# A change to a kernel

A Trainium2 kernel in Tile. Each change is traced through the code before it is run; then its result is given, and at the end why.

## The inputs

From the reference program:

~~~python
D_MODEL = 1024
BATCH = 1
SEQ = 1024
DEPTH = 1
HYENA_WIDTH = D_MODEL // 2
ATTN_WIDTH = D_MODEL - HYENA_WIDTH
ATTN_HEAD_DIM = 64
ATTN_HEADS = ATTN_WIDTH // (2 * ATTN_HEAD_DIM)
IN_WIDTH = 3 * HYENA_WIDTH + 3 * ATTN_WIDTH
FILTER_EMB_DIM = 33
FILTER_ORDER = 64
FILTER_TARGET = 1e-2
FILTER_FAST_DECAY_PCT = 0.3
FILTER_SLOW_DECAY_PCT = 1.5
D_FF = 4 * D_MODEL
ROPE_THETA = 10000.0
Q_BLOCK = 128
NORM_EPS = 1e-6
SUBLN_EPS = 1e-5
kernel_name = 'hybrid_hyena_diffattn_encoder_block'
F32 = jnp.float32
_first_inputs = setup_inputs
_narrow_inputs = setup_inputs
~~~

The reference program's inputs, by name, type and shape:

~~~text
x: float32 [1, 1024, 1024]
attn_pre_gain: float32 [1, 1024]
attn_post_gain: float32 [1, 1024]
w_in: float32 [1, 1024, 3072]
conv_w: float32 [1, 3, 1536]
conv_b: float32 [1, 1536]
filt_w1: float32 [1, 33, 64]
filt_b1: float32 [1, 64]
filt_w2: float32 [1, 64, 64]
filt_b2: float32 [1, 64]
filt_w3: float32 [1, 64, 64]
filt_b3: float32 [1, 64]
filt_w4: float32 [1, 64, 1024]
filt_freq: float32 [1, 64]
filt_bias: float32 [1, 512]
lam_q1: float32 [1, 64]
lam_k1: float32 [1, 64]
lam_q2: float32 [1, 64]
lam_k2: float32 [1, 64]
subln_gain: float32 [1, 128]
w_out: float32 [1, 1024, 1024]
mlp_pre_gain: float32 [1, 1024]
mlp_post_gain: float32 [1, 1024]
w_up: float32 [1, 1024, 4096]
w_down: float32 [1, 4096, 1024]
~~~

## The kernel

This version passes the check below. Parts that the changes do not touch are left out, as marked.

~~~python
import math
from contextlib import ExitStack
import concourse.bass as bass
import concourse.tile as tile
from concourse import mybir
from concourse.masks import make_identity
from concourse._compat import with_exitstack
F32 = mybir.dt.float32
F32R = mybir.dt.float32r
I32 = mybir.dt.int32
AF = mybir.ActivationFunctionType
ALU = mybir.AluOpType
AX = mybir.AxisListType
PSUM = bass.MemoryType.PSUM
P = 128
D = 1024
L = 1024
KT = D // P
HW = 512
NH = 4
DH = 64
NF = 32
EPS = 1e-6
SUB_EPS = 1e-5
DEPTH = 1
MIX0 = (0,)
MIX = (1, 2)
HP = 100
ORDER = (4, 8, "mlp", 5, 9, "s0", 6, 10, "s1", 7, 11)
LAG = 2
STK = 2
SPLIT = 0
VSTEP = {i: (2 * i, 2 * i + 1) for i in range(4)}
PSTEP = (6, 8, 10, 12, 14, 16, 18, 20)
LAG2 = 4
LAM_INIT = 0.8 - 0.6 * math.exp(0.0)
MAGIC = 12582912.0
PI_LO = 3.1415925
# ... lines 39 to 42 left out
def encoder_block(ctx, tc, a, out):
    nc = tc.nc
    mm = nc.tensor.matmul
    act = nc.scalar.activation
    V = nc.vector
    G = nc.gpsimd
    cp = ctx.enter_context(tc.tile_pool(name="cp", bufs=1))
    sm = ctx.enter_context(tc.tile_pool(name="sm", bufs=4))
    S = ctx.enter_context(tc.tile_pool(name="S", bufs=1))
    psum = {}
    def psum_phase(n, **bufs):
        if "ctx" in psum:
            psum["ctx"].__exit__(None, None, None)
        psum["ctx"] = tc.tile_pool(name=f"ps{n}", bufs=1, space=PSUM, reuse_waits="tile")
        psum["pool"] = psum["ctx"].__enter__()
        psum["bufs"] = bufs
    psum_phase(0, b2=2, b1=4)
    NBUF = {"A": 32, "B": 12, "W": 6, "T": 8, "U": 6}
    def slot(tag, shape, dt, name):
        return S.tile(shape, dt, tag=tag, bufs=NBUF[tag], name=name)
    def bank(name, tag="b1"):
        return psum["pool"].tile([P, 512], F32, tag=tag, bufs=psum["bufs"][tag], name=name)
    def bank2(name):
        return psum["pool"].tile([P, 1024], F32, tag="b2", bufs=psum["bufs"]["b2"], name=name)
    def f32(t):
        return t.bitcast(F32)
    def rsqrt(v, n, name):
        r = sm.tile([P, n], F32, tag="rs_r", name=name + "_r")
        h = sm.tile([P, n], F32, tag="rs_h", name=name + "_h")
        t = sm.tile([P, n], F32, tag="rs_t", name=name + "_t")
        V.tensor_scalar(out=r.bitcast(I32), in0=v.bitcast(I32), scalar1=-0.5, scalar2=1597463007.0,
                        op0=ALU.mult, op1=ALU.add)
        V.tensor_scalar(out=h, in0=v, scalar1=-0.5, scalar2=None, op0=ALU.mult)
        for _ in range(3):
            V.tensor_tensor(out=t, in0=r, in1=r, op=ALU.mult)
            V.tensor_tensor(out=t, in0=t, in1=h, op=ALU.mult)
            V.scalar_tensor_tensor(out=r, in0=t, scalar=1.5, in1=r, op0=ALU.add, op1=ALU.mult)
        return r
    def mean_rstd(ssq, n, name):
        v = sm.tile([P, n], F32, tag="rs_v", name=name + "_v")
        r = sm.tile([P, n], F32, tag="rs_r", name=name + "_r")
        t = sm.tile([P, n], F32, tag="rs_t", name=name + "_t")
        act(out=t, in_=ssq, func=AF.Sqrt, scale=1.0 / D, bias=eps_t)
        V.tensor_scalar(out=v, in0=ssq, scalar1=-0.5 / D, scalar2=-0.5 * EPS, op0=ALU.mult, op1=ALU.add)
        V.reciprocal(out=r, in_=t)
        if n == 1:
            V.scalar_tensor_tensor(out=t, in0=r, scalar=v, in1=r, op0=ALU.mult, op1=ALU.mult)
        else:
            V.tensor_tensor(out=t, in0=r, in1=r, op=ALU.mult)
            V.tensor_tensor(out=t, in0=t, in1=v, op=ALU.mult)
        V.scalar_tensor_tensor(out=r, in0=t, scalar=1.5, in1=r, op0=ALU.add, op1=ALU.mult)
        return r
    eps_t = cp.tile([P, 1], F32, name="eps_t")
    V.memset(eps_t, EPS)
    warm = cp.tile([P, 1], F32, name="warm")
    act(out=warm, in_=eps_t, func=AF.Sqrt)
    ident = cp.tile([P, P], F32, name="ident")
    make_identity(nc, ident)
    ones = cp.tile([P, 1], F32, name="ones")
    V.memset(ones, 1.0)
# ... lines 103 to 105 left out
    def load_x(i):
        xt = slot("T", [P, D], F32, f"x{i}")
        nc.sync.dma_start(out=xt, in_=xv[i // 2, i % 2])
        xs.append(xt)
    for i in range(4):
        load_x(i)
# ... lines 112 to 115 left out
    def load_rows():
        nc.sync.dma_start(out=rows[8:44], in_=a["conv_w"].rearrange("o w (k p) -> (o w k) p", p=P))
        nc.sync.dma_start(out=rows[44:56], in_=a["conv_b"].rearrange("o (k p) -> (o k) p", p=P))
        nc.sync.dma_start(out=rows[56:57], in_=a["subln_gain"])
        for n, nm in enumerate(("filt_b1", "filt_b2", "filt_b3", "filt_freq")):
            nc.sync.dma_start(out=rows[57 + n:58 + n].rearrange("o (g f) -> o g f", g=2),
                              in_=a[nm].rearrange("(o g) f -> o g f", g=1).broadcast_to([1, 2, 64]))
    cols = cp.tile([P, 64], F32, name="cols")
    sub8 = cp.tile([P, 1], F32, name="sub8")
    gcols = cp.tile([P, 8], F32, name="gcols")
    def load_cols(t, to):
        n = t.shape[0]
        colp = bank("colp")
        nc.tensor.transpose(out=colp[:, 0:n], in_=t, identity=ident[0:n, 0:n])
        V.tensor_copy(out=to, in_=colp[:, 0:n])
    def pre_gain(k):
        return gcols[:, k:k + 1]
    def conv_w(w, c):
        return cols[:, 8 + w * 12 + c:9 + w * 12 + c]
    def conv_b(c):
        return cols[:, 44 + c:45 + c]
    def col_raw(w, c, name, tag="W"):
        raw = slot(tag, [P, KT, P], F32, name + "_raw")
        nc.sync.dma_start(out=raw, in_=w.rearrange("(k p) n -> p k n", p=P)[:, :, c * P:(c + 1) * P])
        return raw
    def col_split(raw, name, tag="W"):
        return col_split_as(raw, name, tag, [P, KT, P])
    def col_split_as(raw, name, tag, shape):
        hi = slot(tag, shape, F32R, name + "_hi")
        act(out=hi, in_=raw, func=AF.Copy)
        lo = slot(tag, shape, F32R, name + "_lo")
        G.tensor_tensor(out=lo, in0=raw, in1=f32(hi), op=ALU.subtract)
        return hi, lo
    def col_weights(w, c, name, tag="W"):
        return col_split(col_raw(w, c, name, tag), name, tag)
    wcols = {}
    pj = {}
    def project_k(c, hf, k):
        if c not in pj:
            if c not in wcols:
                wcols[c] = col_weights(a["w_in"][0], c, f"wi{c}")
            pj[c] = bank2(f"pj{c}")
        hi, lo = wcols[c]
        for n, (w, s) in enumerate(((hi, 0), (hi, 1), (lo, 0))):
            mm(out=pj[c][:, hf * 512:hf * 512 + 512], lhsT=w[:, k, :], rhs=hT[k][s][hf],
               start=(k == 0 and n == 0), stop=(k == KT - 1 and n == 2))
    def project(c):
        if c not in pj:
            for hf in range(2):
                for k in range(KT):
                    project_k(c, hf, k)
        return pj[c]
    hT = [[[None, None] for _ in range(2)] for _ in range(KT)]
    ssq = cp.tile([P, 8], F32, name="ssq")
    xn = {}
    def square(i):
        xn[i] = slot("U" if i < 4 else "B", [P, D], F32, f"xn{i}")
        act(out=xn[i], in_=xs[i], func=AF.Square, accum_out=ssq[:, i:i + 1])
    def normalize(i0, n):
        r = mean_rstd(ssq[:, i0:i0 + n], n, f"n1_{i0}")
        for i in range(n):
            V.tensor_scalar(out=xn[i0 + i], in0=xs[i0 + i], scalar1=r[:, i:i + 1], scalar2=None, op0=ALU.mult)
    def norm_t(hf, k):
        tp = bank(f"n1t{hf}_{k}")
        for i in range(4):
            nc.tensor.transpose(out=tp[:, i * P:(i + 1) * P], in_=xn[4 * hf + i][:, k * P:(k + 1) * P], identity=ident)
        hi = slot("A", [P, 512], F32R, f"hT{k}_{hf}_0")
        lo = slot("A", [P, 512], F32R, f"hT{k}_{hf}_1")
        act(out=hi, in_=tp, func=AF.Identity, scale=pre_gain(k))
        V.scalar_tensor_tensor(out=lo, in0=tp, scalar=pre_gain(k), in1=f32(hi), op0=ALU.mult, op1=ALU.subtract)
        hT[k][0][hf], hT[k][1][hf] = hi, lo
    E = mybir.EngineType
    with tc.manual_schedule(engines={E.PE, E.Activation, E.DVE, E.Pool}):
# ... lines 189 to 199 left out
        wcols[4] = col_split(raws[4], "wi4")
# ... lines 201 to 227 left out
        wcols[9] = col_split(raws[9], "wi9", "B")
        for k in range(KT):
            project_k(8, 1, k)
    def short_conv(c, tag, name):
        pt = project(c)
        o = slot(tag, [P, L], F32, name)
        act(out=o, in_=pt, func=AF.Identity, scale=conv_w(1, c), bias=conv_b(c))
        for (w, od, id_, n) in ((0, 256, 0, 768), (0, 1, 768, 255), (2, 0, 256, 768), (2, 768, 1, 255)):
            V.scalar_tensor_tensor(out=o[:, od:od + n], in0=pt[:, id_:id_ + n], scalar=conv_w(w, c),
                                   in1=o[:, od:od + n], op0=ALU.mult, op1=ALU.add)
        return o
    g_dram = [[tc.dram_tile([P, 2, 512], F32, name=f"gd{u}_{m}") for m in range(2)] for u in range(4)]
    q_dram = [[tc.dram_tile([P, 2, 512], F32, name=f"pq{u}_{m}") for m in range(2)] for u in range(4)]
    fwd_cache = {}
    def load_fwd(kt, name):
        ts = []
        for j in range(4):
            t = slot("B", [P, 2, 2, 2, P], F32R, f"fw{name}{kt}_{j}")
            G.dma_start(out=t.rearrange("p a b c k -> p (a b c k)"), in_=a["c_fwd"][kt, j])
            ts.append(t)
        return ts
    def dft(pt, col, fw, cs, rhs):
        n = 0
        for rt in range(2):
            for (s, o) in ((0, 0), (0, 1), (1, 0)):
                mm(out=pt[:, col:col + 256], lhsT=fw[:, rt, cs, s, :], rhs=rhs(o, rt),
                   start=(n == 0), stop=(n == 5))
                n += 1
    def copy_bank(pt, name):
        t = slot("T", [P, 512], F32, name)
        nc.scalar.copy(out=t, in_=pt)
        return t
    def slots_of(b0, b2, b1, b3, o1, o3, name):
# ... lines 261 to 263 left out
        V.tensor_tensor(out=e[:, 0, :], in0=b0, in1=b2s, op=ALU.add)
        V.tensor_tensor(out=e[:, 1, :], in0=b0, in1=b2s, op=ALU.subtract)
        b3s = copy_bank(b3, f"b3{name}")
        V.tensor_tensor(out=o[:, 0, :], in0=b1, in1=b3s, op=ALU.add)
# ... lines 268 to 274 left out
        X = [slot("T", [P, 2, 512], F32, f"X{m}{name}") for m in range(2)]
# ... lines 276 to 279 left out
    def filter_mlp():
# ... lines 281 to 292 left out
        for n in range(3):
# ... lines 294 to 304 left out
            h = cp.tile([P, 512], F32, tag="gb2", name=f"h{n}") if n == 2 else slot("B", [P, 512], F32, f"h{n}")
            act(out=h, in_=ag, func=AF.Sin)
        h3 = h
        w4sd = cp.tile([P, 2, HW], F32, tag="gb1", name="w4sd")
        V.tensor_tensor(out=w4sd[:, 0, :], in0=w4[:, 0, :], in1=w4[:, 1, :], op=ALU.add)
        V.tensor_tensor(out=w4sd[:, 1, :], in0=w4[:, 0, :], in1=w4[:, 1, :], op=ALU.subtract)
        return h3, w4sd
    def filter_spectrum(hf):
# ... lines 313 to 334 left out
        for kt in range(2):
            fw = load_fwd(kt, f"g{hf}")
            def pair(j, cs, name):
                pt = bank(name)
                dft(pt, 0, fw[j], cs, lambda o, rt: hsd[j][o][:, rt, 0, :])
                dft(pt, 256, fw[j], 1 - cs, lambda o, rt: hsd[j][o][:, rt, 1, :])
                return pt
# ... lines 342 to 348 left out
            X = slots_of(b0, b2, b1, b3, o1, o3, nm)
            for m in range(2):
                nc.sync.dma_start(out=g_dram[2 * kt + hf][m], in_=X[m])
    def conv_unit(kt, hf, fw, uv):
        u = 2 * kt + hf
        c0 = hf * 256
        nm = f"u{hf}{kt}"
# ... lines 356 to 361 left out
        X = slots_of(bs[0], bs[2], bs[1], bs[3], None, None, nm)
        Y = []
# ... lines 364 to 379 left out
        V.tensor_tensor(out=ab[:, 0, :], in0=y0, in1=y1, op=ALU.add)
        V.tensor_tensor(out=ab[:, 1, :], in0=y2, in1=y3, op=ALU.add)
        V.tensor_tensor(out=df[:, 0, :], in0=y0, in1=y1, op=ALU.subtract)
        V.tensor_tensor(out=df[:, 1, 0:256], in0=y3[:, 256:512], in1=y2[:, 256:512], op=ALU.subtract)
        V.tensor_tensor(out=df[:, 1, 256:512], in0=y2[:, 0:256], in1=y3[:, 0:256], op=ALU.subtract)
# ... lines 385 to 417 left out
    def rotary(t, hd):
        pt = project(12 + 4 * t + hd)
        nm = f"r{t}{hd}"
# ... lines 421 to 426 left out
        V.tensor_tensor(out=x_, in0=x_, in1=rope[0], op=ALU.mult)
        V.tensor_tensor(out=y_, in0=y_, in1=rope[1], op=ALU.mult)
        V.tensor_tensor(out=x_, in0=x_, in1=y_, op=ALU.add)
        hi, lo = y_.bitcast(F32R), x_.bitcast(F32R)
        act(out=hi, in_=x_, func=AF.Copy)
        G.tensor_tensor(out=lo, in0=x_, in1=y_, op=ALU.subtract)
        nc.sync.dma_start(out=qk_dram[t][hd][0:4:3], in_=f32(hi))
        nc.sync.dma_start(out=qk_dram[t][hd][1:3], in_=f32(lo))
    fw = None
    for hd in range(NH):
        if hd % 2 == 0:
            fw = load_fwd(hd // 2, "u")
# ... lines 439 to 442 left out
    for c in range(4):
        o = short_conv(c, "U", f"x0_{c}")
        nc.sync.dma_start(out=x0_dram[c], in_=o)
    vv = {}
    def v_weights(pr):
        ws = []
        for kh in range(2):
            nm = f"wv{pr}{kh}"
            raw = slot("B", [P, 4, 256], F32, nm + "_raw")
            nc.sync.dma_start(out=raw, in_=a["w_in"][0].rearrange("(k p) n -> p k n", p=P)[:, 4 * kh:4 * kh + 4, 2560 + pr * 256:2816 + pr * 256])
            ws.append(col_split_as(raw, nm, "B", [P, 4, 256]))
        return ws
    def v_tile(pr, ws, i, pt, col):
        hf, q0 = i // 4, (i % 4) * P
        n = 0
        for k in range(KT):
            for (s, o) in ((0, 0), (1, 0), (0, 1)):
                mm(out=pt[:, col:col + 256], lhsT=hT[k][s][hf][:, q0:q0 + P], rhs=ws[k // 4][o][:, k % 4, :],
                   start=(n == 0), stop=(n == 3 * KT - 1))
                n += 1
    def v_split(pr, i, n, pt):
        if (pr, i // 4) not in vv:
            vv[pr, i // 4] = [slot("B", [P, 4, 256], F32R, f"v{pr}{i // 4}_{s}") for s in range(2)]
        dst = [t[:, i % 4:i % 4 + n, :].rearrange("p i e -> p (i e)") for t in vv[pr, i // 4]]
        act(out=dst[0], in_=pt[:, 0:256 * n], func=AF.Copy)
        V.tensor_tensor(out=dst[1], in0=pt[:, 0:256 * n], in1=f32(dst[0]), op=ALU.subtract)
    wv = [v_weights(0)]
    for i in range(0, 8, 2):
        pt = bank(f"v0_{i}")
        for e in range(2):
            v_tile(0, wv[0], i + e, pt, 256 * e)
        v_split(0, i, 2, pt)
    wv.append(v_weights(1))
    ycat = [[[None, None] for _ in range(2)] for _ in range(8)]
    def ycat_tile(c):
        for hf in range(2):
            for s in range(2):
                ycat[c][hf][s] = slot("A", [P, 512], F32R, f"yc{c}_{hf}{s}")
    inv = {}
    def inverse(j, hf):
        if hf == 0:
            for kt in range(2):
                t = slot("T", [P, 2, 2, 256], F32R, f"inv{j}{kt}")
                G.dma_start(out=t.rearrange("p s o r -> p (s o r)"), in_=a["c_inv"][kt, j])
                inv[j, kt] = t
        pqs = {}
        for kt in range(2):
            raw = slot("A", [P, 512], F32, f"pqr{j}{hf}{kt}")
            nc.sync.dma_start(out=raw, in_=q_dram[2 * kt + hf][j % 2][:, j // 2, :])
            hi = slot("A", [P, 512], F32R, f"pqh{hf}{kt}{j}")
            act(out=hi, in_=raw, func=AF.Copy)
            lo = slot("A", [P, 512], F32R, f"pql{hf}{kt}{j}")
            V.tensor_tensor(out=lo, in0=raw, in1=f32(hi), op=ALU.subtract)
            pqs[kt] = (hi, lo)
        xg = slot("A", [P, 2, 256], F32, f"xg{j}{hf}")
        for cc in range(2):
            nc.sync.dma_start(out=xg[:, cc], in_=x0_dram[2 * hf + cc][:, j * 256:j * 256 + 256])
        th, jj = j // 2, j % 2
        pt = bank(f"iv{hf}{j}", "x")
        for cc in range(2):
            n = 0
            for kt in range(2):
                for cs in range(2):
                    for (s, o) in ((0, 0), (0, 1), (1, 0)):
                        mm(out=pt[:, cc * 256:cc * 256 + 256],
                           lhsT=pqs[kt][s][:, cs * 256 + cc * P:cs * 256 + cc * P + P],
                           rhs=inv[j, kt][:, cs, o, :], start=(n == 0), stop=(n == 11))
                        n += 1
        for cc in range(2):
            c = 2 * hf + cc
            V.scalar_tensor_tensor(out=xg[:, cc, :], in0=pt[:, cc * 256:cc * 256 + 256], scalar=1.0 / 1024.0,
                                   in1=xg[:, cc, :], op0=ALU.mult, op1=ALU.mult)
            d0, d1 = (ycat[c][th][s][:, jj * 256:jj * 256 + 256] for s in range(2))
            act(out=d0, in_=xg[:, cc, :], func=AF.Copy)
            G.tensor_tensor(out=d1, in0=xg[:, cc, :], in1=f32(d0), op=ALU.subtract)
    lamv = slot("B", [P, 4, DH], F32, "lamv")
    for n, nm in enumerate(("lam_q1", "lam_k1", "lam_q2", "lam_k2")):
        nc.sync.dma_start(out=lamv[:, n, :], in_=a[nm].broadcast_to([P, DH]))
    lsum = cp.tile([P, 2], F32, name="lsum")
    lprod = slot("B", [P, 2, DH], F32, "lprod")
    for n in range(2):
        V.tensor_tensor(out=lprod[:, n, :], in0=lamv[:, 2 * n, :], in1=lamv[:, 2 * n + 1, :], op=ALU.mult)
    V.tensor_reduce(out=lsum, in_=lprod, axis=AX.X, op=ALU.add)
    lexp = cp.tile([P, 2], F32, name="lexp")
    act(out=lexp, in_=lsum, func=AF.Exp)
    nlam = cp.tile([P, 1], F32, name="nlam")
    V.tensor_tensor(out=nlam, in0=lexp[:, 1:2], in1=lexp[:, 0:1], op=ALU.subtract)
    V.tensor_scalar(out=nlam, in0=nlam, scalar1=LAM_INIT, scalar2=None, op0=ALU.subtract)
    stacks = {}
    def load_stacks(hd):
        even = hd % 2 == 0
        for c in range(2):
            q = slot("W" if even else "T", [P, L], F32R, f"stQ{hd}{c}")
            k = slot("W" if even else "B", [P, L], F32R, f"stK{hd}{c}")
            G.dma_start(out=q, in_=qk_dram[0][hd][2 * c:2 * c + 2])
            G.dma_start(out=k, in_=qk_dram[1][hd][3 * c:3 * c + 1].broadcast_to([2, DH, L]))
            stacks[hd, "Q", c], stacks[hd, "K", c] = q, k
        k = slot("W" if even else "B", [P, L], F32R, f"stk{hd}")
        G.dma_start(out=k, in_=qk_dram[1][hd][1:3])
        stacks[hd, "k"] = k
    soft = {}
    def scores(hd, qt):
        hf, q0 = qt // 4, (qt % 4) * P
        nm = f"{hd}_{qt}"
        if qt == 0:
            soft[hd, "r0"] = sm.tile([P, 8], F32, tag="r0s", name=f"r0s{hd}")
        r0 = soft[hd, "r0"][:, qt:qt + 1]
        nmax = sm.tile([P, 2], F32, tag="nmax", name="nm" + nm)
        r1 = sm.tile([P, 2], F32, tag="r1", name="r1" + nm)
        pp = []
        with tc.high_priority(offset=HP):
            for c in range(2):
                sp = bank2(f"s{c}_{nm}")
                for kh in range(2):
                    ks = slice(kh * 512, kh * 512 + 512)
                    qs = slice(hf * 512 + q0, hf * 512 + q0 + P)
                    mm(out=sp[:, ks], lhsT=stacks[hd, "Q", c][:, qs], rhs=stacks[hd, "K", c][:, ks], start=True, stop=False)
                    mm(out=sp[:, ks], lhsT=stacks[hd, "Q", c][64 * c:64 * c + 64, qs], rhs=stacks[hd, "k"][64 * c:64 * c + 64, ks],
                       start=False, stop=True)
                V.tensor_reduce(out=nmax[:, c:c + 1], in_=sp, axis=AX.X, op=ALU.max, negate=True)
                pc = slot("U", [P, L], F32, f"p{c}_{nm}")
                act(out=pc, in_=sp, func=AF.Exp, bias=nmax[:, c:c + 1], accum_out=r0 if c == 0 else r1[:, 0:1])
                pp.append(pc)
        V.reciprocal(out=r1[:, 1:2], in_=r1[:, 0:1])
        V.scalar_tensor_tensor(out=r1[:, 1:2], in0=r1[:, 1:2], scalar=nlam, in1=r0, op0=ALU.mult, op1=ALU.mult)
        soft[hd, qt] = (pp, r1)
    def mix(hd, qt):
        pp, r1 = soft[hd, qt]
        mode = MIX0[qt % len(MIX0)] if hd == 0 else MIX[qt % len(MIX)]
        if mode == 0:
            V.scalar_tensor_tensor(out=pp[0], in0=pp[1], scalar=r1[:, 1:2], in1=pp[0], op0=ALU.mult, op1=ALU.add)
        else:
            if mode == 1:
                act(out=pp[1], in_=pp[1], func=AF.Copy, scale=r1[:, 1:2])
            else:
                G.tensor_tensor(out=pp[1], in0=pp[1], in1=r1[:, 1:2].broadcast_to([P, L]), op=ALU.mult)
            G.tensor_tensor(out=pp[0], in0=pp[0], in1=pp[1], op=ALU.add)
    def weights_t(hd, qt):
        hf, qq, q2 = qt // 4, (qt // 2) % 2, qt % 2
        nm = f"{hd}_{qt}"
        pp, r1 = soft[hd, qt]
        if not SPLIT:
            mix(hd, qt)
        if qt % 2 == 0:
            soft[hd, "wt"] = [[slot("T", [P, 4, 256], F32R, f"wt{nm}{s}{g}") for s in range(2)] for g in range(2)]
        wt = soft[hd, "wt"]
        for g in range(2):
            tp = bank(f"wtp{nm}{g}", "t")
            for i in range(4):
                nc.tensor.transpose(out=tp[:, i * P:(i + 1) * P], in_=pp[0][:, (4 * g + i) * P:(4 * g + i + 1) * P], identity=ident)
            tv = tp.rearrange("p (i q) -> p i q", i=4)
            dst = [wt[g][s][:, :, q2 * P:q2 * P + P] for s in range(2)]
            act(out=dst[0], in_=tv, func=AF.Copy)
            V.tensor_tensor(out=dst[1], in0=tv, in1=f32(dst[0]), op=ALU.subtract)
        if q2 == 0:
            return
        if qt % 4 == 1:
            soft[hd, hf, "o"] = cp.tile([P, 2, 512], F32, tag=f"gb{1 + hf}", name=f"os{hd}{hf}")
        osb = soft[hd, hf, "o"]
        op = bank(f"o{hd}{hf}{qq}", "o")
        n = 0
        for k in range(8):
            for (s, o) in ((0, 0), (0, 1), (1, 0)):
                mm(out=op[:, 0:256], lhsT=vv[hd // 2, k // 4][s][:, k % 4, (hd % 2) * P:(hd % 2) * P + P], rhs=wt[k // 4][o][:, k % 4, :], start=(n == 0), stop=(n == 23))
                n += 1
        act(out=osb[:, 0, qq * 256:qq * 256 + 256], in_=op[:, 0:256], func=AF.Copy)
        act(out=osb[:, 1, qq * 256:qq * 256 + 256], in_=op[:, 0:256], func=AF.Square)
    def sublayer_norm(hd, halves):
        n = 4 * len(halves)
        nm = f"sl{hd}{halves[0]}"
        sp = bank("q" + nm, "x")
        v = sm.tile([P, n], F32, tag="rs_v", name="v" + nm)
        for h_, hf in enumerate(halves):
            osb = soft[hd, hf, "o"]
            for i in range(4):
                mm(out=sp[:, 4 * h_ + i:4 * h_ + i + 1], lhsT=osb[:, 1, i * P:(i + 1) * P], rhs=ones, start=True, stop=True)
        r0s = soft[hd, "r0"][:, 4 * halves[0]:4 * halves[0] + n]
        V.scalar_tensor_tensor(out=v, in0=r0s, scalar=SUB_EPS, in1=r0s, op0=ALU.mult, op1=ALU.mult)
        V.scalar_tensor_tensor(out=v, in0=sp[:, 0:n], scalar=1.0 / P, in1=v, op0=ALU.mult, op1=ALU.add)
        r = rsqrt(v, n, nm)
        for h_, hf in enumerate(halves):
            osb = soft[hd, hf, "o"]
            bp = bank(f"b{nm}{hf}", "x")
            for i in range(4):
                mm(out=bp[:, i * P:(i + 1) * P], lhsT=r[:, 4 * h_ + i:4 * h_ + i + 1].broadcast_to([P, P]), rhs=ident,
                   start=True, stop=True)
            V.scalar_tensor_tensor(out=osb[:, 1, :], in0=osb[:, 0, :], scalar=sub8, in1=bp, op0=ALU.mult, op1=ALU.mult)
            if hf == 0:
                ycat_tile(4 + hd)
            yd = ycat[4 + hd][hf]
            act(out=yd[0], in_=osb[:, 1, :], func=AF.Copy)
            G.tensor_tensor(out=yd[1], in0=osb[:, 1, :], in1=f32(yd[0]), op=ALU.subtract)
    wo = []
    def out_weights(k):
        tag = "BBBTUUUB"[k]
        hi = slot(tag, [P, D], F32R, f"wo_hi{k}")
        lo = slot(tag, [P, D], F32R, f"wo_lo{k}")
        for h_ in range(2):
            sl = slice(h_ * 512, h_ * 512 + 512)
            raw = sm.tile([P, 512], F32, tag="gr", bufs=2, name=f"wo_raw{k}{h_}")
            nc.sync.dma_start(out=raw, in_=a["w_out"][0, k * P:(k + 1) * P, sl])
            act(out=hi[:, sl], in_=raw, func=AF.Copy)
            G.tensor_tensor(out=lo[:, sl], in0=raw, in1=f32(hi[:, sl]), op=ALU.subtract)
        wo.append((hi, lo))
    psum_phase(1, b2=2, t=2, o=1, x=1)
    load_stacks(0)
    pieces = [(j, hf) for j in range(4) for hf in range(2)]
    todo, mixes = [], []
    for hd in range(NH):
        for qt in range(8):
            scores(hd, qt)
            if SPLIT and mixes:
                mix(*mixes.pop(0))
            if len(todo) >= DEPTH:
                weights_t(*todo.pop(0))
            todo.append((hd, qt))
            mixes.append((hd, qt))
            if hd == 0 and qt in VSTEP:
                pt = bank(f"v1_{qt}", "x")
                for n, i in enumerate(VSTEP[qt]):
                    v_tile(1, wv[1], i, pt, 256 * n)
                v_split(1, VSTEP[qt][0], len(VSTEP[qt]), pt)
            if hd == 0 and qt == 5:
                for c in range(4):
                    ycat_tile(c)
            if qt == 2 and hd > 0:
                sublayer_norm(hd - 1, (0, 1))
            if qt == 6 and hd == NH - 1:
                sublayer_norm(hd, (0,))
            if (8 * hd + qt) in PSTEP:
                inverse(*pieces.pop(0))
            if qt == STK and hd + 1 < NH:
                load_stacks(hd + 1)
            if hd == NH - 1 and qt >= 4:
                out_weights(qt - 4)
    assert not pieces
    if SPLIT:
        mix(*mixes.pop(0))
    for t_ in todo:
        weights_t(*t_)
    for k in range(4, KT):
        out_weights(k)
    sublayer_norm(NH - 1, (1,))
    gb1 = cp.tile([P, D], F32, tag="gb1", name="gb1")
    nc.sync.dma_start(out=gb1, in_=a["attn_post_gain"].broadcast_to([P, D]))
    gb2 = cp.tile([P, D], F32, tag="gb2", name="gb2")
# ... lines 689 to 692 left out
    for i in range(8):
        hf = i // 4
        q0 = (i % 4) * P
        if i % 4 == 0:
            if hf == 0:
                for pr in range(4):
                    ts = [slot("T" if pr < 3 else "B", [P, 2, 512], F32R, f"h2T{hf}{pr}{s}") for s in range(2)]
                    for e in range(2):
                        h2T[hf][2 * pr + e] = [t[:, e, :] for t in ts]
            else:
                for k in range(KT):
                    h2T[hf][k] = [slot("A", [P, 512], F32R, f"h2T{hf}{k}{s}") for s in range(2)]
        if i >= 6:
            wcols["up", i - 6] = col_weights(a["w_up"][0], i - 6, f"wu{i - 6}")
        pt = bank2(f"mix{i}")
        for c in range(8):
            for n, (s, o) in enumerate(((0, 0), (0, 1), (1, 0))):
                for mh in range(2):
                    sl = slice(mh * 512, mh * 512 + 512)
                    mm(out=pt[:, sl], lhsT=ycat[c][hf][s][:, q0:q0 + P], rhs=wo[c][o][:, sl],
                       start=(c == 0 and n == 0), stop=(c == 7 and n == 2))
        xt = slot("W", [P, D], F32, f"xr{i}")
        nc.sync.dma_start(out=xt, in_=xv[i // 2, i % 2])
        t = slot("B", [P, D], F32, f"mt{i}")
        sq = sm.tile([P, 2], F32, tag="sq", name=f"sq{i}")
        act(out=t, in_=pt, func=AF.Square, accum_out=sq[:, 0:1])
        r = mean_rstd(sq[:, 0:1], 1, f"pn{i}")
        V.tensor_tensor(out=t, in0=pt, in1=gb1, op=ALU.mult)
        V.scalar_tensor_tensor(out=xt, in0=t, scalar=r, in1=xt, op0=ALU.mult, op1=ALU.add)
        nc.sync.dma_start(out=x1_dram[i], in_=xt)
        act(out=t, in_=xt, func=AF.Square, accum_out=sq[:, 1:2])
        r = mean_rstd(sq[:, 1:2], 1, f"n2{i}")
        V.tensor_tensor(out=t, in0=xt, in1=gb2, op=ALU.mult)
        V.tensor_scalar(out=t, in0=t, scalar1=r, scalar2=None, op0=ALU.mult)
        for g in range(2):
            tp = bank(f"n2t{i}{g}")
            for k in range(4):
                nc.tensor.transpose(out=tp[:, k * P:(k + 1) * P], in_=t[:, (4 * g + k) * P:(4 * g + k + 1) * P], identity=ident)
            for k in range(4):
                tv = tp[:, k * P:(k + 1) * P]
                dst = [h2T[hf][4 * g + k][s][:, q0:q0 + P] for s in range(2)]
                act(out=dst[0], in_=tv, func=AF.Copy)
                V.tensor_tensor(out=dst[1], in0=tv, in1=f32(dst[0]), op=ALU.subtract)
    gb3 = cp.tile([P, D], F32, tag="gb1", name="gb3")
    nc.sync.dma_start(out=gb3, in_=a["mlp_post_gain"].broadcast_to([P, D]))
    yacc = [[slot("A", [P, 512], F32, f"ya{i}{mh}") for mh in range(2)] for i in range(8)]
    NC = NF // 4
    for c in range(NC):
        wd, gs = [], []
        for ft in range(4):
            f = 4 * c + ft
            hi, lo = wcols["up", f] if f < 2 else col_weights(a["w_up"][0], f, f"wu{f}")
            pt = bank2(f"up{f}")
            gt = [slot("B", [P, L], F32R, f"g{f}_{s}") for s in range(2)]
            for hf in range(2):
                sl = slice(hf * 512, hf * 512 + 512)
                for k in range(KT):
                    for n, (w, s) in enumerate(((hi, 0), (hi, 1), (lo, 0))):
                        mm(out=pt[:, sl], lhsT=w[:, k, :], rhs=h2T[hf][k][s],
                           start=(k == 0 and n == 0), stop=(k == KT - 1 and n == 2))
                gr = sm.tile([P, 512], F32, tag="gr", bufs=2, name=f"gr{f}{hf}")
                act(out=gr, in_=pt[:, sl], func=AF.Relu)
                V.tensor_tensor(out=gr, in0=pt[:, sl], in1=gr, op=ALU.mult)
                act(out=gt[0][:, sl], in_=gr, func=AF.Copy)
                V.tensor_tensor(out=gt[1][:, sl], in0=gr, in1=f32(gt[0][:, sl]), op=ALU.subtract)
            gs.append(gt)
            raw = slot("U", [P, D], F32, f"wd_raw{f}")
            nc.sync.dma_start(out=raw, in_=a["w_down"][0, f * P:(f + 1) * P, :])
            tag = "BTUU"[ft]
            wh = slot(tag, [P, D], F32R, f"wd_hi{f}")
            act(out=wh, in_=raw, func=AF.Copy)
            wl = slot(tag, [P, D], F32R, f"wd_lo{f}")
            G.tensor_tensor(out=wl, in0=raw, in1=f32(wh), op=ALU.subtract)
            wd.append((wh, wl))
        for i in range(8):
            q0 = i * P
            pd = [bank(f"dn{c}_{i}_{mh}") for mh in range(2)]
            order = [(ft, n, mh) for ft in range(4) for n in range(3) for mh in range(2)]
            if c == NC - 1 and i == 7:
                order.sort(key=lambda o_: o_[2])
            for ft, n, mh in order:
                if True:
                    s, o = ((0, 0), (0, 1), (1, 0))[n]
                    if True:
                        mm(out=pd[mh], lhsT=gs[ft][s][:, q0:q0 + P], rhs=wd[ft][o][:, mh * 512:mh * 512 + 512],
                           start=(ft == 0 and n == 0), stop=(ft == 3 and n == 2))
            for mh in range(2):
                ys = yacc[i][mh]
                if c == 0:
                    nc.scalar.copy(out=ys, in_=pd[mh])
                else:
                    V.tensor_tensor(out=ys, in0=pd[mh], in1=ys, op=ALU.add)
            if c == NC - 1:
                xt = slot("W", [P, D], F32, f"xo{i}")
                nc.sync.dma_start(out=xt, in_=x1_dram[i])
                t = slot("W", [P, D], F32, f"ot{i}")
                sq = sm.tile([P, 2], F32, tag="sq", name=f"so{i}")
                for mh in range(2):
                    act(out=t[:, mh * 512:mh * 512 + 512], in_=yacc[i][mh], func=AF.Square, accum_out=sq[:, mh:mh + 1])
                V.tensor_tensor(out=sq[:, 0:1], in0=sq[:, 0:1], in1=sq[:, 1:2], op=ALU.add)
                for mh in range(2):
                    sl = slice(mh * 512, mh * 512 + 512)
                    eng = V if i == 7 and mh == 1 else G
                    eng.tensor_tensor(out=t[:, sl], in0=yacc[i][mh], in1=gb3[:, sl], op=ALU.mult)
                r = mean_rstd(sq[:, 0:1], 1, f"on{i}")
                for mh in range(2):
                    sl = slice(mh * 512, mh * 512 + 512)
                    V.scalar_tensor_tensor(out=xt[:, sl], in0=t[:, sl], scalar=r, in1=xt[:, sl], op0=ALU.mult, op1=ALU.add)
                    nc.sync.dma_start(out=ov[i // 2, i % 2][:, sl], in_=xt[:, sl])
    psum["ctx"].__exit__(None, None, None)
def _round12(x):
    import numpy as np
    u = np.ascontiguousarray(x, np.float32).view(np.uint32).astype(np.uint64)
    u = (u + 0x7FF + ((u >> 12) & 1)) & ~np.uint64(0xFFF)
    return u.astype(np.uint32).view(np.float32)
# ... lines 808 to 817 left out
        for cs, m in enumerate((np.cos(ang), np.sin(ang))):
# ... lines 819 to 843 left out
_INS = ["x", "attn_pre_gain", "attn_post_gain", "w_in", "conv_w", "conv_b", "filt_w1", "filt_b1", "filt_w2", "filt_b2",
        "filt_w3", "filt_b3", "filt_w4", "filt_freq", "filt_bias", "lam_q1", "lam_k1", "lam_q2", "lam_k2", "subln_gain",
        "w_out", "mlp_pre_gain", "mlp_post_gain", "w_up", "w_down"]
def kernel(**inputs):
# ... lines 848 to 854 left out
    for name, v in host.items():
        arrays[f"in_{name}_dram"] = v
        args[name] = nc.dram_tensor(f"in_{name}_dram", v.shape, mybir.dt.from_np(v.dtype), kind="ExternalInput").ap()
    out = nc.dram_tensor("out_0_dram", (1, L, D), F32, kind="ExternalOutput").ap()
# ... lines 859 to 863 left out
~~~

## The check

Each version is built for the chip and then run in the instruction-level simulator with its race detector on. The run must end, and the outputs must be finite and agree with the reference within bounds. A version can fail by a data race, a semaphore race, a deadlock, NaN or inf, wrong values, a read of memory that it has not written, or a refusal by the build. The simulator fills memory that was never written with NaN and refuses most reads of bytes that still belong to an earlier tile. Tile gives a tile its slot at its first write; tiles of one tag take their slots in the order in which the code first writes them, while other ready work may be reordered; a deadlock over slots is found when the kernel is built.

## Change 1, to the kernel above

~~~diff
--- before.py
+++ after.py
@@ -29,9 +29,11 @@
 ORDER = (4, 8, "mlp", 5, 9, "s0", 6, 10, "s1", 7, 11)
 LAG = 2
 STK = 2
-SPLIT = 0
+LATE = 0
+ET = mybir.EngineType
+MAN = {ET.PE, ET.Activation, ET.DVE, ET.Pool}
 VSTEP = {i: (2 * i, 2 * i + 1) for i in range(4)}
-PSTEP = (6, 8, 10, 12, 14, 16, 18, 20)
+PSTEP = (7, 9, 11, 13, 15, 17, 19, 21)
 LAG2 = 4
 LAM_INIT = 0.8 - 0.6 * math.exp(0.0)
 MAGIC = 12582912.0
@@ -73,10 +75,14 @@
         V.tensor_scalar(out=r.bitcast(I32), in0=v.bitcast(I32), scalar1=-0.5, scalar2=1597463007.0,
                         op0=ALU.mult, op1=ALU.add)
         V.tensor_scalar(out=h, in0=v, scalar1=-0.5, scalar2=None, op0=ALU.mult)
+        yield
         for _ in range(3):
             V.tensor_tensor(out=t, in0=r, in1=r, op=ALU.mult)
+            yield
             V.tensor_tensor(out=t, in0=t, in1=h, op=ALU.mult)
+            yield
             V.scalar_tensor_tensor(out=r, in0=t, scalar=1.5, in1=r, op0=ALU.add, op1=ALU.mult)
+            yield
         return r
     def mean_rstd(ssq, n, name):
         v = sm.tile([P, n], F32, tag="rs_v", name=name + "_v")
@@ -479,24 +485,30 @@
             for s in range(2):
                 ycat[c][hf][s] = slot("A", [P, 512], F32R, f"yc{c}_{hf}{s}")
     inv = {}
-    def inverse(j, hf):
+    pqs = {}
+    def inverse_load(j, hf):
         if hf == 0:
             for kt in range(2):
                 t = slot("T", [P, 2, 2, 256], F32R, f"inv{j}{kt}")
                 G.dma_start(out=t.rearrange("p s o r -> p (s o r)"), in_=a["c_inv"][kt, j])
                 inv[j, kt] = t
-        pqs = {}
         for kt in range(2):
             raw = slot("A", [P, 512], F32, f"pqr{j}{hf}{kt}")
             nc.sync.dma_start(out=raw, in_=q_dram[2 * kt + hf][j % 2][:, j // 2, :])
             hi = slot("A", [P, 512], F32R, f"pqh{hf}{kt}{j}")
-            act(out=hi, in_=raw, func=AF.Copy)
             lo = slot("A", [P, 512], F32R, f"pql{hf}{kt}{j}")
-            V.tensor_tensor(out=lo, in0=raw, in1=f32(hi), op=ALU.subtract)
-            pqs[kt] = (hi, lo)
+            pqs[j, hf, kt] = (hi, lo, raw)
         xg = slot("A", [P, 2, 256], F32, f"xg{j}{hf}")
         for cc in range(2):
             nc.sync.dma_start(out=xg[:, cc], in_=x0_dram[2 * hf + cc][:, j * 256:j * 256 + 256])
+        pqs[j, hf] = xg
+    def inverse_split(j, hf):
+        for kt in range(2):
+            hi, lo, raw = pqs[j, hf, kt]
+            act(out=hi, in_=raw, func=AF.Copy)
+            V.tensor_tensor(out=lo, in0=raw, in1=f32(hi), op=ALU.subtract)
+    def inverse(j, hf):
+        xg = pqs[j, hf]
         th, jj = j // 2, j % 2
         pt = bank(f"iv{hf}{j}", "x")
         for cc in range(2):
@@ -505,13 +517,14 @@
                 for cs in range(2):
                     for (s, o) in ((0, 0), (0, 1), (1, 0)):
                         mm(out=pt[:, cc * 256:cc * 256 + 256],
-                           lhsT=pqs[kt][s][:, cs * 256 + cc * P:cs * 256 + cc * P + P],
+                           lhsT=pqs[j, hf, kt][s][:, cs * 256 + cc * P:cs * 256 + cc * P + P],
                            rhs=inv[j, kt][:, cs, o, :], start=(n == 0), stop=(n == 11))
                         n += 1
         for cc in range(2):
-            c = 2 * hf + cc
             V.scalar_tensor_tensor(out=xg[:, cc, :], in0=pt[:, cc * 256:cc * 256 + 256], scalar=1.0 / 1024.0,
                                    in1=xg[:, cc, :], op0=ALU.mult, op1=ALU.mult)
+        for cc in range(2):
+            c = 2 * hf + cc
             d0, d1 = (ycat[c][th][s][:, jj * 256:jj * 256 + 256] for s in range(2))
             act(out=d0, in_=xg[:, cc, :], func=AF.Copy)
             G.tensor_tensor(out=d1, in0=xg[:, cc, :], in1=f32(d0), op=ALU.subtract)
@@ -541,69 +554,75 @@
         G.dma_start(out=k, in_=qk_dram[1][hd][1:3])
         stacks[hd, "k"] = k
     soft = {}
-    def scores(hd, qt):
+    def score(n, c):
+        hd, qt = divmod(n, 8)
         hf, q0 = qt // 4, (qt % 4) * P
         nm = f"{hd}_{qt}"
-        if qt == 0:
-            soft[hd, "r0"] = sm.tile([P, 8], F32, tag="r0s", name=f"r0s{hd}")
-        r0 = soft[hd, "r0"][:, qt:qt + 1]
-        nmax = sm.tile([P, 2], F32, tag="nmax", name="nm" + nm)
-        r1 = sm.tile([P, 2], F32, tag="r1", name="r1" + nm)
-        pp = []
-        with tc.high_priority(offset=HP):
-            for c in range(2):
-                sp = bank2(f"s{c}_{nm}")
-                for kh in range(2):
-                    ks = slice(kh * 512, kh * 512 + 512)
-                    qs = slice(hf * 512 + q0, hf * 512 + q0 + P)
-                    mm(out=sp[:, ks], lhsT=stacks[hd, "Q", c][:, qs], rhs=stacks[hd, "K", c][:, ks], start=True, stop=False)
-                    mm(out=sp[:, ks], lhsT=stacks[hd, "Q", c][64 * c:64 * c + 64, qs], rhs=stacks[hd, "k"][64 * c:64 * c + 64, ks],
-                       start=False, stop=True)
-                V.tensor_reduce(out=nmax[:, c:c + 1], in_=sp, axis=AX.X, op=ALU.max, negate=True)
-                pc = slot("U", [P, L], F32, f"p{c}_{nm}")
-                act(out=pc, in_=sp, func=AF.Exp, bias=nmax[:, c:c + 1], accum_out=r0 if c == 0 else r1[:, 0:1])
-                pp.append(pc)
+        if c == 0:
+            if qt == 0:
+                soft[hd, "r0"] = sm.tile([P, 8], F32, tag="r0s", name=f"r0s{hd}")
+            soft["m", n] = sm.tile([P, 2], F32, tag="nmax", name="nm" + nm)
+            soft["r", n] = sm.tile([P, 2], F32, tag="r1", name="r1" + nm)
+            soft["p", n] = []
+        nmax = soft["m", n]
+        sp = bank2(f"s{c}_{nm}")
+        for kh in range(2):
+            ks = slice(kh * 512, kh * 512 + 512)
+            qs = slice(hf * 512 + q0, hf * 512 + q0 + P)
+            mm(out=sp[:, ks], lhsT=stacks[hd, "Q", c][:, qs], rhs=stacks[hd, "K", c][:, ks], start=True, stop=False)
+            mm(out=sp[:, ks], lhsT=stacks[hd, "Q", c][64 * c:64 * c + 64, qs], rhs=stacks[hd, "k"][64 * c:64 * c + 64, ks],
+               start=False, stop=True)
+        V.tensor_reduce(out=nmax[:, c:c + 1], in_=sp, axis=AX.X, op=ALU.max, negate=True)
+        pc = slot("U", [P, L], F32, f"p{c}_{nm}")
+        act(out=pc, in_=sp, func=AF.Exp, bias=nmax[:, c:c + 1],
+            accum_out=soft[hd, "r0"][:, qt:qt + 1] if c == 0 else soft["r", n][:, 0:1])
+        soft["p", n].append(pc)
+    def ratio(n):
+        hd, qt = divmod(n, 8)
+        r1 = soft["r", n]
         V.reciprocal(out=r1[:, 1:2], in_=r1[:, 0:1])
-        V.scalar_tensor_tensor(out=r1[:, 1:2], in0=r1[:, 1:2], scalar=nlam, in1=r0, op0=ALU.mult, op1=ALU.mult)
-        soft[hd, qt] = (pp, r1)
-    def mix(hd, qt):
-        pp, r1 = soft[hd, qt]
-        mode = MIX0[qt % len(MIX0)] if hd == 0 else MIX[qt % len(MIX)]
-        if mode == 0:
+        V.scalar_tensor_tensor(out=r1[:, 1:2], in0=r1[:, 1:2], scalar=nlam, in1=soft[hd, "r0"][:, qt:qt + 1],
+                               op0=ALU.mult, op1=ALU.mult)
+    def mode(n):
+        return MIX0[n % len(MIX0)] if n < 8 else MIX[n % len(MIX)]
+    def mix(n):
+        pp, r1 = soft["p", n], soft["r", n]
+        if mode(n) == 0:
             V.scalar_tensor_tensor(out=pp[0], in0=pp[1], scalar=r1[:, 1:2], in1=pp[0], op0=ALU.mult, op1=ALU.add)
         else:
-            if mode == 1:
+            if mode(n) == 1:
                 act(out=pp[1], in_=pp[1], func=AF.Copy, scale=r1[:, 1:2])
             else:
                 G.tensor_tensor(out=pp[1], in0=pp[1], in1=r1[:, 1:2].broadcast_to([P, L]), op=ALU.mult)
             G.tensor_tensor(out=pp[0], in0=pp[0], in1=pp[1], op=ALU.add)
-    def weights_t(hd, qt):
-        hf, qq, q2 = qt // 4, (qt // 2) % 2, qt % 2
-        nm = f"{hd}_{qt}"
-        pp, r1 = soft[hd, qt]
-        if not SPLIT:
-            mix(hd, qt)
-        if qt % 2 == 0:
-            soft[hd, "wt"] = [[slot("T", [P, 4, 256], F32R, f"wt{nm}{s}{g}") for s in range(2)] for g in range(2)]
-        wt = soft[hd, "wt"]
+    def weights_t(n):
+        q2 = n % 2
+        if q2 == 0:
+            soft["wt", n // 2] = [[slot("T", [P, 4, 256], F32R, f"wt{n}{s}{g}") for s in range(2)] for g in range(2)]
+        wt = soft["wt", n // 2]
+        tps = []
         for g in range(2):
-            tp = bank(f"wtp{nm}{g}", "t")
+            tp = bank(f"wtp{n}{g}", "t")
             for i in range(4):
-                nc.tensor.transpose(out=tp[:, i * P:(i + 1) * P], in_=pp[0][:, (4 * g + i) * P:(4 * g + i + 1) * P], identity=ident)
-            tv = tp.rearrange("p (i q) -> p i q", i=4)
+                nc.tensor.transpose(out=tp[:, i * P:(i + 1) * P], in_=soft["p", n][0][:, (4 * g + i) * P:(4 * g + i + 1) * P], identity=ident)
+            tps.append(tp)
+        for g in range(2):
+            tv = tps[g].rearrange("p (i q) -> p i q", i=4)
             dst = [wt[g][s][:, :, q2 * P:q2 * P + P] for s in range(2)]
             act(out=dst[0], in_=tv, func=AF.Copy)
             V.tensor_tensor(out=dst[1], in0=tv, in1=f32(dst[0]), op=ALU.subtract)
-        if q2 == 0:
-            return
-        if qt % 4 == 1:
+    def values(m):
+        hd, hf, qq = m // 4, (m // 2) % 2, m % 2
+        wt = soft["wt", m]
+        if qq == 0:
             soft[hd, hf, "o"] = cp.tile([P, 2, 512], F32, tag=f"gb{1 + hf}", name=f"os{hd}{hf}")
         osb = soft[hd, hf, "o"]
         op = bank(f"o{hd}{hf}{qq}", "o")
         n = 0
         for k in range(8):
             for (s, o) in ((0, 0), (0, 1), (1, 0)):
-                mm(out=op[:, 0:256], lhsT=vv[hd // 2, k // 4][s][:, k % 4, (hd % 2) * P:(hd % 2) * P + P], rhs=wt[k // 4][o][:, k % 4, :], start=(n == 0), stop=(n == 23))
+                mm(out=op[:, 0:256], lhsT=vv[hd // 2, k // 4][s][:, k % 4, (hd % 2) * P:(hd % 2) * P + P],
+                   rhs=wt[k // 4][o][:, k % 4, :], start=(n == 0), stop=(n == 23))
                 n += 1
         act(out=osb[:, 0, qq * 256:qq * 256 + 256], in_=op[:, 0:256], func=AF.Copy)
         act(out=osb[:, 1, qq * 256:qq * 256 + 256], in_=op[:, 0:256], func=AF.Square)
@@ -618,8 +637,10 @@
                 mm(out=sp[:, 4 * h_ + i:4 * h_ + i + 1], lhsT=osb[:, 1, i * P:(i + 1) * P], rhs=ones, start=True, stop=True)
         r0s = soft[hd, "r0"][:, 4 * halves[0]:4 * halves[0] + n]
         V.scalar_tensor_tensor(out=v, in0=r0s, scalar=SUB_EPS, in1=r0s, op0=ALU.mult, op1=ALU.mult)
+        yield
         V.scalar_tensor_tensor(out=v, in0=sp[:, 0:n], scalar=1.0 / P, in1=v, op0=ALU.mult, op1=ALU.add)
-        r = rsqrt(v, n, nm)
+        yield
+        r = yield from rsqrt(v, n, nm)
         for h_, hf in enumerate(halves):
             osb = soft[hd, hf, "o"]
             bp = bank(f"b{nm}{hf}", "x")
@@ -632,6 +653,7 @@
             yd = ycat[4 + hd][hf]
             act(out=yd[0], in_=osb[:, 1, :], func=AF.Copy)
             G.tensor_tensor(out=yd[1], in0=osb[:, 1, :], in1=f32(yd[0]), op=ALU.subtract)
+            yield
     wo = []
     def out_weights(k):
         tag = "BBBTUUUB"[k]
@@ -645,44 +667,70 @@
             G.tensor_tensor(out=lo[:, sl], in0=raw, in1=f32(hi[:, sl]), op=ALU.subtract)
         wo.append((hi, lo))
     psum_phase(1, b2=2, t=2, o=1, x=1)
+    pieces = [(j, hf) for j in range(4) for hf in range(2)]
+    slow = []
+    def tick(k=1):
+        for _ in range(k):
+            if slow:
+                try:
+                    next(slow[0])
+                except StopIteration:
+                    slow.pop(0)
     load_stacks(0)
-    pieces = [(j, hf) for j in range(4) for hf in range(2)]
-    todo, mixes = [], []
-    for hd in range(NH):
-        for qt in range(8):
-            scores(hd, qt)
-            if SPLIT and mixes:
-                mix(*mixes.pop(0))
-            if len(todo) >= DEPTH:
-                weights_t(*todo.pop(0))
-            todo.append((hd, qt))
-            mixes.append((hd, qt))
-            if hd == 0 and qt in VSTEP:
-                pt = bank(f"v1_{qt}", "x")
-                for n, i in enumerate(VSTEP[qt]):
-                    v_tile(1, wv[1], i, pt, 256 * n)
-                v_split(1, VSTEP[qt][0], len(VSTEP[qt]), pt)
-            if hd == 0 and qt == 5:
+    NQ = 8 * NH
+    with tc.manual_schedule(engines=MAN):
+        for n in range(NQ + 3):
+            if n < NQ:
+                score(n, 0)
+                tick()
+                score(n, 1)
+                tick()
+            if n == 32:
+                tick(20)
+            if n % 2 == 0 and n >= 4:
+                values(n // 2 - 2)
+                tick()
+            if n < NQ and not LATE:
+                ratio(n)
+                mix(n)
+            if n in (STK, 8 + STK, 16 + STK):
+                load_stacks(n // 8 + 1)
+            if 0 <= n - 2 < NQ:
+                weights_t(n - 2)
+                tick()
+            if n < NQ and LATE:
+                ratio(n)
+                mix(n)
+            if n < 4:
+                pt = bank(f"v1_{n}", "x")
+                for e in range(2):
+                    v_tile(1, wv[1], 2 * n + e, pt, 256 * e)
+                v_split(1, 2 * n, 2, pt)
+            if n == 5:
                 for c in range(4):
                     ycat_tile(c)
-            if qt == 2 and hd > 0:
-                sublayer_norm(hd - 1, (0, 1))
-            if qt == 6 and hd == NH - 1:
-                sublayer_norm(hd, (0,))
-            if (8 * hd + qt) in PSTEP:
-                inverse(*pieces.pop(0))
-            if qt == STK and hd + 1 < NH:
-                load_stacks(hd + 1)
-            if hd == NH - 1 and qt >= 4:
-                out_weights(qt - 4)
-    assert not pieces
-    if SPLIT:
-        mix(*mixes.pop(0))
-    for t_ in todo:
-        weights_t(*t_)
+            if n in PSTEP:
+                i = PSTEP.index(n)
+                if i == 0:
+                    inverse_load(*pieces[0])
+                    inverse_split(*pieces[0])
+                inverse(*pieces[i])
+            if n + 1 in PSTEP and n + 1 != PSTEP[0]:
+                inverse_split(*pieces[PSTEP.index(n + 1)])
+            if n + 2 in PSTEP and n + 2 != PSTEP[0]:
+                inverse_load(*pieces[PSTEP.index(n + 2)])
+            if n % 8 == 2 and n >= 10:
+                slow.append(sublayer_norm(n // 8 - 1, (0, 1) if n < 32 else (1,)))
+            if n == 30:
+                slow.append(sublayer_norm(NH - 1, (0,)))
+            if n >= 27 and n - 27 < 4:
+                out_weights(n - 27)
+            tick()
+        values(NQ // 2 - 1)
     for k in range(4, KT):
         out_weights(k)
-    sublayer_norm(NH - 1, (1,))
+    for _ in sublayer_norm(NH - 1, (1,)):
+        pass
     gb1 = cp.tile([P, D], F32, tag="gb1", name="gb1")
     nc.sync.dma_start(out=gb1, in_=a["attn_post_gain"].broadcast_to([P, D]))
     gb2 = cp.tile([P, D], F32, tag="gb2", name="gb2")
~~~

### Trace

1. The hunks in order.
   - Constants: `SPLIT` goes, `LATE = 0` and `MAN` arrive, and `PSTEP` becomes 7..21 in odd steps.
   - `rsqrt`: it becomes a generator with yields; tags rs_r, rs_h, rs_t.
   - `inverse`: it is split into `inverse_load`, `inverse_split` and `inverse`; tags A and T, PSUM tag x.
   - `scores`: it becomes `score(n, c)`, `ratio`, `mode`, `mix`; tags U, nmax, r1, r0s and PSUM b2.
   - `weights_t`/`values`: transposes (T, PSUM t) are separated from the value product (PSUM o, cp tags gb1 and gb2, one slot each).
   - `sublayer_norm`: it becomes a generator advanced by `tick`.
   - Main loop: one loop over n = 0..34 inside `tc.manual_schedule(engines=MAN)`, where PE, Activation, DVE and Pool keep written order. The tail drains one more `sublayer_norm`.

2. Does every `rsqrt` caller handle a generator? The printed caller uses `r = yield from rsqrt(v, n, nm)`, and `return r` supplies the value. `mean_rstd` does not call it. Parts of `filter_mlp` and others are left out and are not guessed at. The printed use is sound.

3. Are the inverse pieces loaded and split before use? At n=7, i=0: load(0,0), split(0,0), inverse(0,0). Also at n=7, `n + 2 = 9` loads piece 1. At n=8, `n + 1 = 9` splits piece 1, and at n=9 inverse(0,1) runs. At n=21 the last piece, index 7, was loaded at 19 and split at 20. Every key `pqs[j, hf, kt]` exists before its read. inv0 is last read at n=9, and inv1 is loaded later in that same trip.

4. Is tag U (6 slots) enough? After `score(n, 1)` both tiles of n and the first tiles of n-1 and n-2 are live, which is four. `weights_t(n - 2)` reads `soft["p", n-2][0]` before `score(n+1, 0)`. At n=2: the first tiles of p0 and p1 and both of p2, four tiles, then weights_t(0). At n=31: p29 to p31. The window fits.

5. Tag T (8 slots): at n=2 the Q stacks of head 1 take 2 and wt pair 0 takes 4. At n=4 `values(0)` reads pair 0 before `weights_t(2)` writes pair 1. At n=7 inv0 adds 2, making 2+4+2 = 8, since the next pair comes only after the values of the earlier one. It holds on this trip.

6. Tag A (32 slots): ycat[0..3] takes 16, one piece takes 2 raw + 2 hi + 2 lo + 1 xg = 7, and ycat of heads 0 and 1 takes 8, so 31 around n=18. Piece loads end at n=19. No excess is visible.

7. PSUM tag x has one bank. Could a norm hold it across an `inverse`? The norm's first step writes sp with `mm(out=sp[...])`, and its second step reads sp on Vector. The first runs in the closing `tick()` of n=10, the second after `score(11, 0)`. The inverse of n=11 comes later in that trip. The same spacing holds at 18/19, 26/27 and 30/31. The bp bank is written and read inside one step. No cycle over x arises there.

8. How many resumptions does the norm need?
   - #1 ends after v from r0s, #2 after the sp read.
   - #3 ends after rsqrt's two tensor_scalars.
   - #4 to #12 are the three rounds of three operations.
   - #13 returns r and handles hf=0: bp, `V.scalar_tensor_tensor(out=osb[:, 1, :], in0=osb[:, 0, :], ...)`, `act(out=yd[0], in_=osb[:, 1, :], ...)`.
   - #14 handles hf=1.

   So os00, the head 0 half 0 tile in gb1, is last read in resumption #13.

9. When is gb1 wanted again? `values(m)` with `qq == 0` makes `cp.tile([P, 2, 512], F32, tag=f"gb{1 + hf}", ...)` and writes it with `act(out=osb[:, 0, ...])`. For head 1, half 0, m=4, and `n // 2 - 2 = 4` gives n=12. The pool `cp` has `bufs=1`.

10. Ticks between the append at n=10 and `values(4)` at n=12:
    - n=10: the closing tick, #1.
    - n=11: two after the scores, one after weights_t(9), one closing, so #2 to #5. n is odd, so there is no values tick.
    - n=12: two after the scores, #6 and #7. Then `values(4)` is called.

    Seven resumptions have happened and #13 is still missing. After values(4), n=12 gives #8 (values), #9 (weights_t), #10 (closing). At n=13 the score ticks give #11 and #12, and the weights_t tick gives #13.

11. Could the wait resolve anyway? os10's first write is an Activation instruction of n=12. It needs the only gb1 slot, released after all accessors of os00. One accessor is the Activation copy `act(out=yd[0], in_=osb[:, 1, :])` of #13, written at n=13. Activation is in `MAN`, so that copy stands behind the os10 write on the same engine; the Trainium skill says ScalarE's queue is strict FIFO. The write waits for the copy and the copy for the write. A different slot is not available and reordering is switched off for this engine. The cycle does not depend on timing.

12. Did the older order avoid this? It called `sublayer_norm(hd - 1, (0, 1))` whole at qt=2, while the next head's gb1 tile came with its weights_t of qt=1, called at that same qt=2 just before. In that version this region was not manually scheduled and the norm's order was the scheduler's; also `soft` keys differ by head. Correction to that comparison: weights_t(1,1) sits at qt=2 before the norm, so reordering alone did not obviously make room there.

13. Does that comparison weaken step 11? With DEPTH=1, qt=2 calls `weights_t(*todo.pop(0))` for (hd,1), and `if qt % 4 == 1` allocates os for head hd before the norm of hd-1 is written. The two writes have no data dependence, so a scheduler free to move ready work could issue the norm while the os write waited. The new version fixes Activation's order, which removes exactly that freedom. The cycle in step 11 therefore stands.

14. Remaining: the loop reaches n=34, so `values(15)` runs there and again after the loop. It rewrites equal data in the same osb. The n=34 append starts a head 3 norm that gets one step and is abandoned; the tail runs a complete one. This is redundant work, with repeated tile names, but not wrong values by the printed lines.

15. Ranking: the duplicate tail work is harmless on its face, and tags U, T, A and x hold. The single gb1 slot at n=12 closes a circle on the in-order Activation stream, on every schedule. The forecast is a deadlock over slots, found when the kernel is built.

Verdict before the run: it deadlocks (chance of passing: 6 in 100).

### Result

The version deadlocked.

~~~text
DeadlockException: Deadlock detected!
Tile wo_raw10_5244 (needed by I-5245, InstDMACopy from kernel.py::665) is waiting for a slot of tag 'gr' of pool 'sm' (bufs=2); all of that tag's slots are held by wo_raw00_5161, wo_raw01_5165.
Tile stk1_3229 (needed by I-3230, InstDMACopy from kernel.py::554) is waiting for a slot of tag 'B' of pool 'S' (bufs=12); all of that tag's slots are held by stK10_3222, stK11_3226, v00_0_2851, v00_1_2852, v01_0_2955, v01_1_2956, v10_0_3124, v10_1_3125, wv10_hi_3012, wv10_lo_3014, wv11_hi_3018, wv11_lo_3020.
Tile v1_3_3337 (needed by I-3338, InstMatmult from kernel.py::466) is waiting for a slot of tag 'x' of pool 'ps1' (bufs=1); all of that tag's slots are held by v1_2_3249.
If the tiles on a line above must be live at the same time, raise bufs= for their tag or give some of them another tag.
  line 907, in kernel: with tile.TileContext(nc, schedule_with_timeline_sim=True) as tc:
~~~

## Trying a fix

Tag B's twelve holders are stK10, stK11, four v0 halves, v10_0, v10_1 and four wv1 splits; stk1 waits. The change put load_stacks(1) before the v step of n=2, so stk1 precedes v11_0 and v11_1 in tag B. The wv1 splits are released only after the matmuls of n=3, whose bank v1_3 waits for v1_2. That bank needs v_split of n=2, which first writes v11_0, queued behind stk1: a circle. On gr, wo_raw10 merely waits for casts not reached. The repair must place v11 before the stacks, as before the change. The gb1 circle of steps 9 to 11 lies later and recurs at n=20 and n=28: each norm must be drained before `values` takes gb1 again.

~~~diff
--- before.py
+++ after.py
@@ -686,5 +686,5 @@
                 score(n, 1)
                 tick()
-            if n == 32:
+            if n in (12, 20, 28, 32):
                 tick(20)
             if n % 2 == 0 and n >= 4:
@@ -694,6 +694,4 @@
                 ratio(n)
                 mix(n)
-            if n in (STK, 8 + STK, 16 + STK):
-                load_stacks(n // 8 + 1)
             if 0 <= n - 2 < NQ:
                 weights_t(n - 2)
@@ -707,4 +705,6 @@
                     v_tile(1, wv[1], 2 * n + e, pt, 256 * e)
                 v_split(1, 2 * n, 2, pt)
+            if n in (STK, 8 + STK, 16 + STK):
+                load_stacks(n // 8 + 1)
             if n == 5:
                 for c in range(4):
~~~

At n=2 the ten older B tiles plus v11_0 and v11_1 make twelve; the stacks then wait only for n=3, which needs none of them. Draining at n=12, 20 and 28 finishes the remaining norm steps, including #13 and #14, before os10, os20 and os30 are written. T peaks at eight, A at 32. The tightest spot is wo_lo2 at n=29, a thirteenth B tile, which score(31, 1) should release without needing Pool. Left-out lines remain a smaller risk. Chance of passing: 77 in 100.

The patched version passed the check.

The run confirms the patched version under the check, not on a chip; the two cures were never tried apart, so the `gb1` one is unproven alone. The patch cures the fault. It gives up the earlier stack load and the spreading of late norm steps. "each norm must be drained" is too strong: `gb1` needs only resumption #13. The slot for `wo_lo2` comes a step earlier than the try says: `stK30` is last read by `score(31, 0)`. The repeated `values(NQ // 2 - 1)` could still go.

## Why change 1 failed

The deciding rule is Tile's, as the check gives it: tiles of one tag are first written in code order, so a tile that waits for a slot holds back every later one of its tag. In the first kernel `load_stacks(hd + 1)` stood after the `VSTEP` block of qt=2. The `v11` pair took the last two slots, and the stacks waited behind it harmlessly.

On a chip. The build stops while the instructions are being ordered, so no program exists and nothing reaches a chip.

The trace in hindsight. The forecast of a deadlock was right. The cause was not the one reported: steps 8 to 11 decided it on `gb1`, which the message does not name. No step counted tag `B` or set the moved `load_stacks(1)` against the `v` step of n=2; step 5 counts only its Q stacks, on tag `T`.

Step 15, "tags U, T, A and x hold": `x` is in the reported circle. Its ranking of "the single gb1 slot at n=12" first is false: the block forms between n=2 and n=3.

Step 6, "31 around n=18": 16 + 7 + 8 is 31, but head 1's ycat is written in resumptions #13 and #14, at n=21.

Recounted, the norm has had 7 resumptions before `values(4)` and needs 13, so the `gb1` circle likely lay behind the reported one; no run stopped at it.

To carry over. When the first write of a tile, such as a load, is moved ahead of first writes of other tiles of the same tag, count that tag's live tiles at the new place, and check whether the release it waits for depends on tiles now queued behind it.
